# A change to a kernel

A Trainium2 kernel in raw Bass. Each change is traced through the code before it is run; then its result is given, and at the end why.

## The inputs

From the reference program:

~~~python
D_MODEL = 1024
BATCH = 1
SEQ = 512
DEPTH = 2
GRID_W = 64
CTX_LEN = 256
N_MIXERS = 3
N_MOD = 9
EPS = 1e-6
ROPE_BASE = 10000.0
D_FF = 128 * ((8 * D_MODEL + 3 * 128 - 1) // (3 * 128))
MLA_HEADS = D_MODEL // 128
MLA_NOPE = 128
MLA_ROPE = 64
MLA_V = 128
MLA_Q_RANK = 3 * D_MODEL // 8
MLA_KV_RANK = D_MODEL // 4
Q_BLOCK = 128
RET_HEADS = D_MODEL // 256
RET_DK = 256
RET_DV = 512
RET_CHUNK = 128
S5_GROUP = 16
S5_GROUPS = D_MODEL // S5_GROUP
S5_STATE = 64
S5_CHUNK = 128
DT_MIN = 1e-3
DT_MAX = 1e-1
N_MLA = (DEPTH + N_MIXERS - 1) // N_MIXERS
N_RET = (DEPTH + N_MIXERS - 2) // N_MIXERS
N_S5 = (DEPTH + N_MIXERS - 3) // N_MIXERS
kernel_name = 'hybrid_mla_retention_s5_dit'
~~~

The reference program's inputs, by name, type and shape:

~~~text
x: float32 [1, 512, 1024]
c: float32 [1, 1024]
ctx: float32 [1, 256, 1024]
c_ctx: float32 [1024]
ada_w: float32 [2, 1024, 9216]
ada_b: float32 [2, 9216]
norm_g: float32 [2, 3, 1024]
ffn_w_in: float32 [2, 2, 1024, 5632]
ffn_w_out: float32 [2, 2, 2816, 1024]
mla_w_in: float32 [1, 1024, 704]
mla_q_norm: float32 [1, 384]
mla_kv_norm: float32 [1, 256]
mla_w_uq: float32 [1, 384, 1536]
mla_w_ukv: float32 [1, 256, 2048]
mla_q_gain: float32 [1, 192]
mla_k_gain: float32 [1, 192]
mla_w_o: float32 [1, 1024, 1024]
ret_w_in: float32 [1, 1024, 6144]
ret_log1m_gamma: float32 [1, 2, 4]
ret_gn_gain: float32 [1, 2048]
ret_w_o: float32 [1, 2048, 1024]
s5_lam_re: float32 [0, 2, 64, 64]
s5_lam_im: float32 [0, 2, 64, 64]
s5_log_dt: float32 [0, 2, 64]
s5_b_re: float32 [0, 2, 64, 64, 16]
s5_b_im: float32 [0, 2, 64, 64, 16]
s5_c_re: float32 [0, 2, 64, 16, 64]
s5_c_im: float32 [0, 2, 64, 16, 64]
s5_d: float32 [0, 1024]
s5_glu_w: float32 [0, 1024, 2048]
s5_glu_b: float32 [0, 2048]
~~~

## The kernel

This version passes the check below. Parts that the changes do not touch are left out, as marked.

~~~python
from contextlib import ExitStack, contextmanager
import numpy as np
import concourse.bass as bass
from concourse import mybir
F32 = mybir.dt.float32
F32R = mybir.dt.float32r
ACT = mybir.ActivationFunctionType
ALU = mybir.AluOpType
AX_X = mybir.AxisListType.X
P = 128
D = 1024
KD = D // P
S, L = 512, 256
T = S + L
D_FF = P * ((8 * D + 3 * P - 1) // (3 * P))
BLOCKS = D_FF // (2 * P)
UNIT = 2048
N_MOD = 9
EPS = 1e-6
HEADS, NOPE, ROPE, DV = 8, 128, 64, 128
# ... lines 21 to 23 left out
FFN_UNITS = 3 * BLOCKS
MLA_PRE_UNITS, MLA_PAIR_UNITS, RET_UNITS = 3, 4, 8
N_UNITS = 4 * FFN_UNITS + MLA_PRE_UNITS + MLA_PAIR_UNITS * PAIRS + RET_UNITS * RET_HEADS
# ... lines 27 to 37 stand in the diff
A_BANKS = (1, 4, 6)
B_BANKS = (2, 5, 3, 5)
W_BANKS = (0, 3, 2, 5)
FIRST_CTX = ((2, 0, 5, L), (6, 0, 7, L))
# ... lines 42 to 53 stand in the diff
        self.n, self.i, self.per = {}, None, {}
    def ahead(self, sem, n):
        k = self.n.get(sem.name, 0) + n
        if self.i is None or not self.per.get(sem.name):
            return k
        return self.i * self.per[sem.name] + k
    def next(self, sem, n=1):
        v = self.ahead(sem, n)
        self.n[sem.name] = self.n.get(sem.name, 0) + n
        return v
    @contextmanager
    def loop(self, eng, times, per):
        before = dict(self.n)
        self.per = {s.name: v for s, v in per.items()}
        with eng.Fori(0, times) as i:
            self.i = i
            yield i
        took = {k: v - before.get(k, 0) for k, v in self.n.items() if v != before.get(k, 0)}
        assert took == self.per, f"an iteration takes {took}"
# ... lines 73 to 79 stand in the diff
        def sem(name):
            return ctx.enter_context(nc.semaphore(name))
        ps = ctx.enter_context(nc.psum_tensor("ps", [P, 8, 512], F32))
        h = sb("h", [P, KD, T])
        xnh = sb("xnh", [P, KD, T], F32R)
        xnl = sb("xnl", [P, KD, T], F32R)
        raw = sb("raw", [P, 2, UNIT])
        wh = sb("wh", [P, 2, UNIT], F32R)
        wl = sb("wl", [P, 2, UNIT], F32R)
# ... lines 89 to 95 stand in the diff
        lg = sb("lg", [P, 5, 8])
        row = sb("row", [P, 3, 2])
        eps = sb("eps", [P, 1])
        table = sb("table", [P, 1])
        def v(name):
# ... lines 101 to 115 stand in the diff
        ckvn = sb("ckvn", [P, 2, 2, T], F32R, mla_mem)
        krr = sb("krr", [P, 2, T], F32R, mla_mem)
# ... lines 118 to 143 left out
        loaded, x_loaded = sem("loaded"), sem("x_loaded")
        raw_full = [sem(f"raw_full{s}") for s in range(2)]
        w_hi = [sem(f"w_hi{s}") for s in range(2)]
# ... lines 147 to 152 stand in the diff
        sq_done, sq_added, ms_full, std_done = sem("sq_done"), sem("sq_added"), sem("ms_full"), sem("std_done")
        rms_ready, rms_full = sem("rms_ready"), sem("rms_full")
        prod_done, xn_hi, xn_ready = sem("prod_done"), sem("xn_hi"), sem("xn_ready")
        glu_full, silu_done, hid_done = sem("glu_full"), sem("silu_done"), sem("hid_done")
        hid_hi, hid_ready = sem("hid_hi"), sem("hid_ready")
        y_full, y_added = sem("y_full"), sem("y_added")
        item_full, item_sq, item_ms, item_std = sem("item_full"), sem("item_sq"), sem("item_ms"), sem("item_std")
        item_inv, item_rms = sem("item_inv"), sem("item_rms")
        item_v, item_swapped, item_rot = sem("item_v"), sem("item_swapped"), sem("item_rot")
        item_hi, item_ready = sem("item_hi"), sem("item_ready")
        v_full, v_hi, v_ready = sem("v_full"), sem("v_hi"), sem("v_ready")
        s_full, max_done, exp_done, p_done = sem("s_full"), sem("max_done"), sem("exp_done"), sem("p_done")
        pt_full, pt_hi, pt_ready = sem("pt_full"), sem("pt_hi"), sem("pt_ready")
# ... lines 166 to 170 left out
        sc_full, sc_val, sc_hi, sc_ready = sem("sc_full"), sem("sc_val"), sem("sc_hi"), sem("sc_ready")
        osum_ready, mu_full, cen_done = sem("osum_ready"), sem("mu_full"), sem("cen_done")
        vsq_done, vsq_added, var_full, rstd_done = sem("vsq_done"), sem("vsq_added"), sem("var_full"), sem("rstd_done")
        g_full, g_silu, g_val, g_hi, g_ready = sem("g_full"), sem("g_silu"), sem("g_val"), sem("g_hi"), sem("g_ready")
        stored = sem("stored")
        def two_tiles(bank):
            return ps[:, bank, :].rearrange("p (t e) -> p t e", t=2)
        def mod_col(layer, which):
            a = (layer * N_MOD + which) * KD
            return mods[:, a:a + KD, :]
        block = ctx.enter_context(nc.Block())
        @block.sync
        def _(sp):
# ... lines 184 to 192 stand in the diff
                    sp.dma_start(raw[:, s, :], weights[bass.ds(i * 2 + (2 + s), 1)].rearrange("u p e -> (u p) e")
                                 ).then_inc(raw_full[s], 16)
            if N_UNITS % 2:
                sp.wait_ge(w_ready[0], c.next(w_ready[0]))
                sp.dma_start(raw[:, 0, :], weights[N_UNITS - 1]).then_inc(raw_full[0], 16)
            c.next(y_added, 1 + 3 * KD * (BLOCKS + 1) + 2 * KD * PAIRS + KD * (2 * RET_HEADS + 1) + KD * (BLOCKS - 1))
            for m in range(KD):
                sp.wait_ge(y_added, c.next(y_added))
                sp.dma_start(out[m], h[:, m, 0:S]).then_inc(stored, 16)
            sp.wait_ge(stored, 16 * KD)
# ... lines 203 to 219 stand in the diff
            c.next(xn_ready, 2 * KD)
# ... lines 221 to 230 stand in the diff
        @block.tensor
        def _(pe):
            c = Count()
            mm = nc.tensor.matmul
            def three(dst, lhs, rhs, first, last, rows=slice(0, P)):
                mm(dst, lhs[1][rows], rhs[0][rows], start=first, stop=False)
                mm(dst, lhs[0][rows], rhs[1][rows], start=False, stop=False)
                return mm(dst, lhs[0][rows], rhs[0][rows], start=False, stop=last)
            def w(s, a, n=P):
                return wh[:, s, a:a + n], wl[:, s, a:a + n]
            def xn(k, a, n):
                return xnh[:, k, a:a + n], xnl[:, k, a:a + n]
# ... lines 243 to 248 left out
            def spread(banks, inv, n_tok, halves=1):
                n, m = n_tok // 4, P // halves
                for i in range(halves):
                    for g in range(4):
                        col = 2 * g + i
# ... lines 254 to 260 left out
            def norm_sums(i, parts=STREAMS):
                t0, n = parts[i]
                pe.wait_ge(sq_added, c.next(sq_added, SUMS))
                quarter_sums(7, L + P * i, ssum[:, t0:t0 + n], n, True, False)
                pe.wait_ge(sq_done, c.next(sq_done, KD))
                quarter_sums(7, L + P * i, act_buf[:, 0, t0:t0 + n], n, False, True).then_inc(ms_full, 1)
            def norm_spread(i, parts=STREAMS):
                n = parts[i][1] // 4
                pe.wait_ge(rms_ready, c.next(rms_ready))
                for g in range(4):
                    ins = mm(ps[:, 6 + i, g * n:g * n + n], quarter[:, 2 * g:2 * g + 1].to_broadcast([P, P]),
                             rms[:, P * i:P * i + n], start=True, stop=True)
                ins.then_inc(rms_full, 1)
            def last_y(y, parts=STREAMS):
                for m in range(KD):
                    if m == 2:
                        pe.wait_ge(y_added, c.ahead(y_added, 0))
                    if m >= 3:
                        pe.wait_ge(y_added, c.next(y_added))
                    y(m, parts[0], A_BANKS[m % 3], 0).then_inc(y_full, 1)
                for m in range(KD):
                    if m == 6:
                        pe.wait_ge(y_added, c.ahead(y_added, 3 + 4))
                    y(m, parts[1], B_BANKS[m // 2], L * (m % 2)).then_inc(y_full, 1)
                    if m == 1:
                        norm_sums(0, parts)
# ... lines 287 to 293 stand in the diff
                    for k in range(KD):
                        if fresh:
                            pe.wait_ge(xn_ready, c.next(xn_ready))
                        ins = three(ps[:, bank, col:col + n], w(s, k * 256 + half * P), xn(k, t0, n), k == 0, k == KD - 1)
                    return ins
                def up(j, s, y_left=None):
                    pe.wait_ge(w_ready[s], c.next(w_ready[s]))
                    pe.wait_ge(hid_done, c.next(hid_done))
                    groups = [(1, 3 * j + 1, 0, STREAMS[0]), (0, 3 * j, 0, STREAMS[0])] + \
                        [(0, 3 * j + 2, 0, STREAMS[1]), (1, 3 * j + 2, L, STREAMS[1])] * (n_streams - 1)
                    for g, (half, bank, col, part) in enumerate(groups):
                        if g == 1 and y_left is not None:
# ... lines 306 to 311 stand in the diff
                    for k in range(KD):
                        pe.wait_ge(xn_ready, c.next(xn_ready))
                        for half, bank in ((1, 1), (0, 0)):
                            three(ps[:, bank, 0:n], w(s0, k * 256 + half * P), xn(k, t0, n), k == 0, k == KD - 1)
                    pe.wait_ge(w_ready[s1], c.next(w_ready[s1]))
                    chain(1, s1, 4, 0, parts[0])
# ... lines 318 to 333 stand in the diff
                    for m in range(KD):
                        if m in (1, 2):
                            pe.wait_ge(hid_done, c.ahead(hid_done, m))
                        if m >= 3:
                            pe.wait_ge(y_added, c.next(y_added))
                        for i, (t0, n) in enumerate(streams):
                            for kk in range(2):
                                ins = three(ps[:, Y_SETS[m % 3][i], 0:n], w(s, kk * D + m * P),
# ... lines 342 to 348 stand in the diff
                    up(1, s1)
                    down(0, s0)
                    up(0, s1, y_left=3)
# ... lines 352 to 354 left out
                pe.wait_ge(w_ready[s0], c.next(w_ready[s0]))
# ... lines 356 to 365 left out
                else:
                    for m in range(KD):
                        if m < 2:
                            pe.wait_ge(y_added, c.ahead(y_added, m - 1))
                        if m >= 3:
                            pe.wait_ge(y_added, c.next(y_added))
# ... lines 372 to 381 stand in the diff
                    for k in range(ks):
                        ins = three(ps[:, sets[n_item % 3][i], 0:n], lhs(k), rhs(k, t0, n), k == 0, k == ks - 1)
                ins.then_inc(item_full, 1)
            def item_sum(bank, at=L, first=True, last=True, mat=ones):
                pe.wait_ge(item_sq, c.next(item_sq))
                quarter_sums(bank, at, sqb, T, first, last, mat).then_inc(item_ms, 1)
# ... lines 388 to 429 left out
            slot = s1
# ... lines 431 to 660 left out
        def _(act):
            c = Count()
            fn = nc.scalar.activation
            def split_hi(s, n=UNIT):
                act.wait_ge(raw_full[s], c.next(raw_full[s], 16))
                fn(wh[:, s, 0:n], raw[:, s, 0:n], ACT.Copy).then_inc(w_hi[s], 1)
            def c_silu():
                act.wait_ge(c_full, c.next(c_full, 16))
                fn(c_act[:], c_act[:], ACT.Silu).then_inc(c_ready, 1)
# ... lines 670 to 677 left out
            def sqrt_table():
                fn(table[:], eps[:], ACT.Sqrt)
# ... lines 680 to 685 left out
            def norm_hi(i, m, layer, k, parts=STREAMS):
                t0, n = parts[i]
                act.wait_ge(prod_done, c.next(prod_done))
                fn(xnh[:, m, t0:t0 + n], act_buf[:, m % 2, t0:t0 + n], ACT.Identity,
                   bias=mod_col(layer, 3 * k)[:, m, (t0 == S):(t0 == S) + 1]).then_inc(xn_hi, 1)
# ... lines 691 to 717 left out
            def ffn(n_streams, slot, after=None, load_c=False, last=False):
                n_tok = (S, T)[n_streams - 1]
                def up(j, par, s, first=False, refill=True):
                    act.wait_ge(glu_full, c.next(glu_full))
                    a, a_at = FIRST_CTX[j][0:2] if first else (3 * j + 2, 0)
# ... lines 723 to 734 left out
                def down(s, refill=True):
                    act.wait_ge(y_full, c.next(y_full, KD))
                    if refill:
                        split_hi(s)
# ... lines 739 to 744 left out
                def body(refill=True):
                    up(0, 1, s0)
                    up(1, 1, s1)
                    down(s0)
                    up(0, 0, s1)
                    up(1, 0, s0, refill=refill)
                    down(s1, refill=refill)
                per = {glu_full: 4, hid_ready: 4, hid_done: 4, y_full: 16, raw_full[0]: 48, raw_full[1]: 48}
# ... lines 753 to 762 left out
                act.wait_ge(hid_ready, c.next(hid_ready, 2))
                c.next(y_added, KD * (BLOCKS - 1))
# ... lines 765 to 792 stand in the diff
                act.wait_ge(item_full, c.next(item_full))
                if n_ready:
# ... lines 795 to 800 left out
                fn(sqb[:, S:T], ps[:, sets[n_item % 3][1], 0:L], ACT.Square).then_inc(item_sq, 1)
# ... lines 802 to 832 left out
            slot = s1
            tiles = [(hh, q) for hh in range(2) for q in (4, 5, 0, 1, 2, 3)]
            def exponent(n, hh, q):
# ... lines 836 to 839 left out
                fn(nrm[:, e, cols[0]:cols[1]], flat[:, cols[0]:cols[1]], ACT.Exp, bias=row[:, 0, b:b + 1],
                   accum_out=row[:, 1, b:b + 1]).then_inc(exp_done, 1)
# ... lines 842 to 964 left out
        def _(dve):
            c = Count()
            tt, ts, stt = nc.vector.tensor_tensor, nc.vector.tensor_scalar, nc.vector.scalar_tensor_tensor
            def split_lo(s, n=UNIT):
                dve.wait_ge(w_hi[s], c.next(w_hi[s]))
                tt(wl[:, s, 0:n], raw[:, s, 0:n], wh[:, s, 0:n].bitcast(F32), ALU.subtract).then_inc(w_ready[s], 1)
            def step(ins):
                ins.then_inc(dve_step, 1)
                dve.wait_ge(dve_step, c.next(dve_step))
            def ada_unit(s, half):
                dve.wait_ge(ada_full[s], c.next(ada_full[s], 16))
                for t in range(2):
                    w = adaw[:, s, t * D:t * D + D]
                    for j, prod in enumerate((ada_prod[:, t, :], w)):
                        ins = nc.vector.tensor_tensor_reduce(
                            out=prod, in0=w, in1=c_act[:, j, :], scale=1.0, scalar=0.0, op0=ALU.mult, op1=ALU.add,
# ... lines 981 to 995 stand in the diff
                g0 = _cols["norm_g"][0] + (layer * 3 + k) * 2 * KD
                gain = vec[:, g0:g0 + 2 * KD].rearrange("p (k j) -> p k j", j=2)
                step(stt(out=coef[:, 0, :, :], in0=mod_col(layer, 3 * k + 1), scalar=1.0, in1=gain,
                         op0=ALU.add, op1=ALU.mult))
            def add_square(m, part):
                t0, n = part
                dve.wait_ge(sq_done, c.next(sq_done, 2 if m == 1 else 1))
                if m > 1:
                    dve.wait_ge(sq_added, c.next(sq_added))
                tt(ssum[:, t0:t0 + n], ssum[:, t0:t0 + n], act_buf[:, (m - 1) % 2, t0:t0 + n], ALU.add).then_inc(sq_added, 1)
                if m == SUMS:
                    c.next(sq_added)
                    c.next(sq_done)
# ... lines 1009 to 1012 left out
            def normed(i, layer, k, parts=STREAMS, early=None):
# ... lines 1014 to 1016 left out
                shift = mod_col(layer, 3 * k)
# ... lines 1018 to 1044 left out
            def last_y(layer, k, s, parts=STREAMS, early=None):
# ... lines 1046 to 1057 left out
                split_lo(s)
                for m in (4, 6) if early is not None else (6,):
                    add_pair(m, parts[1], banks)
                for m in range(1, KD - 1):
                    add_square(m, parts[1])
                inverse_rms(1, parts)
                gate_coefs(layer, k)
                normed(1, layer, k, parts)
            def add_y(m, n_streams, n_y=None):
                n_y = m if n_y is None else n_y
                dve.wait_ge(y_full, c.next(y_full))
                for i, (t0, n) in enumerate(STREAMS[:n_streams]):
                    bank = Y_SETS[n_y % 3][i]
# ... lines 1071 to 1077 stand in the diff
                        split_lo(s)
                    b, b_at = FIRST_CTX[j][2:4] if first else (3 * j + 2, L)
                    dve.wait_ge(silu_done, c.next(silu_done))
                    ins = tt(act_buf[:, j, 0:S], act_buf[:, j, 0:S], ps[:, 3 * j + 1, :], ALU.mult)
                    if n_streams == 2:
                        ins = tt(act_buf[:, j, S:T], act_buf[:, j, S:T], ps[:, b, b_at:b_at + L], ALU.mult)
                    ins.then_inc(hid_done, 1)
                    dve.wait_ge(hid_hi, c.next(hid_hi))
                    tt(hidl[:, par, j, 0:n_tok], act_buf[:, j, 0:n_tok], hidh[:, par, j, 0:n_tok].bitcast(F32),
# ... lines 1087 to 1126 stand in the diff
                    down(s0, s1)
                    up(0, 0, s1)
                    up(1, 0)
                    down(None, s0)
                if last:
                    down(None)
# ... lines 1133 to 1138 stand in the diff
            step(ts(vec[:, a:b], vec[:, a:b], (NOPE + ROPE) ** -0.5, None, ALU.mult))
            dve.wait_ge(lg_step, c.next(lg_step))
            ts(lg[:, 1, :], lg[:, 0, :], -1.0, 1.0, ALU.mult, ALU.add).then_inc(lg_step, 1)
            dve.wait_ge(lg_step, c.next(lg_step, 2))
            step(ts(lg[:, 3, :], lg[:, 1, :], 1.0, None, ALU.is_equal))
            stt(out=lg[:, 4, :], in0=lg[:, 1, :], scalar=-1.0, in1=lg[:, 3, :], op0=ALU.add, op1=ALU.add)
            step(tt(lg[:, 2, :], lg[:, 2, :], lg[:, 3, :], ALU.add))
            step(nc.vector.reciprocal(lg[:, 4, :], lg[:, 4, :]))
# ... lines 1147 to 1170 stand in the diff
            def inverse():
                dve.wait_ge(item_std, c.next(item_std))
# ... lines 1173 to 1208 left out
            slot = s1
# ... lines 1210 to 1286 left out
            with c.loop(dve, PAIRS - 1, {item_std: 5, item_hi: 5, item_swapped: 1, v_hi: 3, s_full: 12, exp_done: 12,
                                         pt_hi: 12, o_hi: 4, y_full: 16, w_hi[0]: 2, w_hi[1]: 2, item_rms: 5,
# ... lines 1289 to 1296 stand in the diff
            gn0 = _cols["gn"][0]
            def head(i, last=False):
                def at(n):
# ... lines 1300 to 1305 left out
                ts(rt_flat[:, 0:640], dist[:, 256:DIST_W], -float(S), nlgb, ALU.add, ALU.mult).then_inc(dec_done, 1)
# ... lines 1307 to 1342 left out
                for jc in range(7):
                    if jc < 6:
# ... lines 1345 to 1347 left out
                        table = dec_flat[:, 384 - P * jc:384 - P * jc + S] if jc < 4 else \
# ... lines 1349 to 1405 left out
def _chunks(w, n_out):
    i, o = w.shape
    return w.reshape(i // P, P, o // n_out, n_out).transpose(2, 1, 0, 3).reshape(o // n_out, P, -1)
# ... lines 1409 to 1415 left out
def _ffn_units(w_in, w_out):
    a, b = _chunks(w_in[:, :D_FF], P), _chunks(w_in[:, D_FF:], P)
    up = np.concatenate([a.reshape(-1, P, KD, P), b.reshape(-1, P, KD, P)], 3).reshape(-1, P, UNIT)
    down = _rows(w_out, 2)
# ... lines 1420 to 1435 left out
def _ret_units(w_in, w_o):
    hdk, hdv = RET_HEADS * RET_DK, RET_HEADS * RET_DV
    u = _chunks(w_in, 256)
    q, k, val, gate = u[:4], u[4:8], u[8:16], u[16:24]
# ... lines 1440 to 1447 left out
def _tables():
    mats = np.zeros((P, N_MATS), np.float32)
    mats[:, 2 * P:2 * P + 32] = 1.0
    mats[:64, 2 * P + 32:2 * P + 48] = mats[64:, 2 * P + 48:2 * P + 64] = 1.0
# ... lines 1452 to 1459 stand in the diff
    sign = np.where((np.arange(64) & 16) == 0, -1.0, 1.0).astype(np.float32)[:, None]
    rope = np.stack([np.cos(ang), np.sin(ang) * sign], 1)
    rope = np.concatenate([rope, rope], 0).astype(np.float32)
# ... lines 1463 to 1466 left out
def kernel(**inputs):
# ... lines 1468 to 1475 left out
    units += _ret_units(a["ret_w_in"][0], a["ret_w_o"][0])
    units += _ffn_units(fi[1, 1], fo[1, 1])
# ... lines 1478 to 1484 stand in the diff
        return np.repeat(col(x), 2, axis=1)
# ... lines 1486 to 1498 stand in the diff
    args = [nc.dram_tensor(k, t.shape, F32, kind="ExternalInput").ap() for k, t in arrays.items()]
    out = nc.dram_tensor("out", (KD, P, S), F32, kind="ExternalOutput").ap()
# ... lines 1501 to 1503 left out
~~~

## The check

Each version is built for the chip and then run in the instruction-level simulator with its race detector on. The run must end, and the outputs must be finite and agree with the reference within bounds. A version can fail by a data race, a semaphore race, a deadlock, NaN or inf, wrong values, a read of memory that it has not written, or a refusal by the build. The simulator fills memory that was never written with NaN and refuses most reads of bytes that still belong to an earlier tile.

## Change 1, to the kernel above

~~~diff
--- before.py
+++ after.py
@@ -27,11 +27,10 @@
 ADA_UNITS = 2 * N_MOD * D // 256
 ADA_PER = 2
 ADA_0 = 2 * D // 256
-ADA_GATE = D // 256
-ADA_LOOP = ADA_PER * (BLOCKS // 2)
-ADA_1 = ADA_0 + 2 * ADA_GATE + 2 * ADA_LOOP
-ADA_2 = ADA_1 + ADA_PER + 2 * ADA_LOOP
-assert ADA_2 + 2 * ADA_PER + ADA_LOOP == ADA_UNITS
+ADA_BODY = 2 * ADA_PER
+ADA_1 = ADA_0 + (1 + BLOCKS // 2) * ADA_BODY
+ADA_2 = ADA_1 + (1 + BLOCKS // 2) * ADA_BODY
+assert ADA_2 + (BLOCKS // 2 - 1) * ADA_BODY == ADA_UNITS
 Y_SETS = ((6, 7), (0, 2), (3, 5))
 STREAMS = ((0, S), (S, L))
 HALVES = ((0, L), (L, L))
@@ -42,12 +41,12 @@
 SUMS = KD - 2
 _cols = {}
 _at = 0
-for _name, _n in (("ada_b", 2 * N_MOD * KD), ("norm_g", 6 * KD * 2), ("q_norm", 3), ("kv_norm", 2),
+for _name, _n in (("c", KD * 2), ("ada_b", 2 * N_MOD * KD), ("norm_g", 6 * KD * 2), ("q_norm", 3), ("kv_norm", 2),
                   ("qg_nope", 1), ("qg_rope", 1), ("kg_nope", 1), ("kg_rope", 1), ("gn", 16), ("log1m", 8)):
     _cols[_name] = (_at, _at + _n)
     _at += _n
 N_VEC = _at
-N_MATS = 2 * P + 72
+N_MATS = 2 * P + 74
 DIST_W = 896
 class Count:
     def __init__(self):
@@ -73,7 +72,7 @@
         for k, v in took.items():
             self.n[k] = before.get(k, 0) + v * times
         self.i, self.per = None, {}
-def build(nc, weights, ada, c_rows, vecs, consts, x_in, rope_mla, rope_ret, dist_in, out):
+def build(nc, weights, ada0, ada, c_rows, vecs, consts, x_in, rope_mla, rope_ret, dist_in, out):
     with ExitStack() as ctx:
         def sb(name, shape, dt=F32, where=ctx):
             return where.enter_context(nc.sbuf_tensor(name, shape, dt))
@@ -89,7 +88,8 @@
         mats = sb("mats", [P, N_MATS])
         swap, ident = mats[:, 0:P], mats[:, P:2 * P]
         ones, ones64 = mats[:, 2 * P:2 * P + 32], mats[:, 2 * P + 32:2 * P + 64]
-        quarter = mats[:, 2 * P + 64:N_MATS]
+        pick = mats[:, 2 * P + 64:2 * P + 66]
+        quarter = mats[:, 2 * P + 66:N_MATS]
         vec = sb("vec", [P, N_VEC])
         mods = sb("mods", [P, 2 * N_MOD * KD, 2])
         coef = sb("coef", [P, 2, KD, 2])
@@ -101,15 +101,22 @@
             a, b = _cols[name]
             return vec[:, a:b]
         ffn_mem = ExitStack()
-        hidh = sb("hidh", [P, 2, 2, T], F32R, ffn_mem)
-        hidl = sb("hidl", [P, 2, 2, T], F32R, ffn_mem)
         act_buf = sb("act_buf", [P, 2, T], F32, ffn_mem)
         ssum = sb("ssum", [P, T], F32, ffn_mem)
         rms = sb("rms", [P, T // 4], F32, ffn_mem)
+        start_mem = ExitStack()
+        c_col = sb("c_col", [P, KD, 32], F32, start_mem)
+        ada_rows = sb("ada_rows", [P, 2, 256], F32, start_mem)
+        start_mem.close()
+        c_act = sb("c_act", [P, 2, D], F32, ffn_mem)
+        start_mem = ExitStack()
+        ada_w = sb("ada_w", [P, ADA_0, UNIT], F32, start_mem)
+        start_mem.close()
+        hidh = sb("hidh", [P, 2, 2, T], F32R, ffn_mem)
+        hidl = sb("hidl", [P, 2, 2, T], F32R, ffn_mem)
         adaw = sb("adaw", [P, 2, UNIT], F32, ffn_mem)
-        c_act = sb("c_act", [P, 2, D], F32, ffn_mem)
         ada_prod = sb("ada_prod", [P, 2, D], F32, ffn_mem)
-        ada_sum = sb("ada_sum", [P, 2 * ADA_PER, 2], F32, ffn_mem)
+        ada_sum = sb("ada_sum", [P, 3 * ADA_PER, 2], F32, ffn_mem)
         ffn_mem.close()
         mla_mem = ExitStack()
         cqn = sb("cqn", [P, 2, 3, T], F32R, mla_mem)
@@ -147,6 +154,9 @@
         w_ready = [sem(f"w_ready{s}") for s in range(2)]
         ada_full = [sem(f"ada_full{s}") for s in range(2)]
         ada_used, ada_evac = sem("ada_used"), sem("ada_evac")
+        ada0_full, ada0_sum, ada0_row = sem("ada0_full"), sem("ada0_sum"), sem("ada0_row")
+        ada0_psum, ada0_evac = sem("ada0_psum"), sem("ada0_evac")
+        c_set, ctx_loaded = sem("c_set"), sem("ctx_loaded")
         c_full, c_ready = sem("c_full"), sem("c_ready")
         tab_full = sem("tab_full")
         dve_step = sem("dve_step")
@@ -184,9 +194,12 @@
             c = Count()
             sp.dma_start(vec[:], vecs).then_inc(loaded, 16)
             sp.dma_start(mats[:], consts).then_inc(loaded, 16)
-            sp.dma_start(h[:], x_in).then_inc(x_loaded, 16)
-            for s in range(2):
-                sp.dma_start(raw[:, s, :], weights[s]).then_inc(raw_full[s], 16)
+            sp.dma_start(h[:, :, 0:S], x_in[:, :, 0:S]).then_inc(x_loaded, 16)
+            for u in range(ADA_0):
+                sp.dma_start(ada_w[:, u, :], ada0[u]).then_inc(ada0_full, 16)
+                if u in (1, 3):
+                    sp.dma_start(raw[:, u // 2, :], weights[u // 2]).then_inc(raw_full[u // 2], 16)
+            sp.dma_start(h[:, :, S:T], x_in[:, :, S:T]).then_inc(ctx_loaded, 16)
             with c.loop(sp, (N_UNITS - 2) // 2, {w_ready[0]: 1, w_ready[1]: 1}) as i:
                 for s in range(2):
                     sp.wait_ge(w_ready[s], c.next(w_ready[s]))
@@ -203,17 +216,19 @@
         @block.gpsimd
         def _(pool):
             c = Count()
-            pool.dma_start(c_act[:].rearrange("p j d -> p (j d)"), c_rows).then_inc(c_full, 16)
-            for s in range(2):
-                pool.dma_start(adaw[:, s, :], ada[s]).then_inc(ada_full[s], 16)
             def ada_loop(first, times):
                 with c.loop(pool, times, {ada_used: 2}) as i:
-                    for j in range(2):
-                        s = (first + j) % 2
+                    for s in range(2):
                         pool.wait_ge(ada_used, c.next(ada_used))
-                        pool.dma_start(adaw[:, s, :], ada[bass.ds(i * 2 + (first + j), 1)].rearrange("u p e -> (u p) e")
+                        pool.dma_start(adaw[:, s, :], ada[bass.ds(i * 2 + (first + s), 1)].rearrange("u p e -> (u p) e")
                                        ).then_inc(ada_full[s], 16)
-            mid = ADA_1
+            def ada_start(first):
+                pool.dma_start(c_act[:].rearrange("p j d -> p (j d)"), c_rows).then_inc(c_full, 16)
+                for s in range(2):
+                    pool.dma_start(adaw[:, s, :], ada[first + s]).then_inc(ada_full[s], 16)
+            pool.wait_ge(ada0_psum, ADA_0 // 2)
+            ada_start(0)
+            mid = ADA_1 - ADA_0
             assert mid % 2 == 0 and ADA_UNITS % 2 == 0
             ada_loop(2, (mid - 2) // 2)
             c.next(ada_used, 2)
@@ -221,10 +236,8 @@
             pool.wait_ge(xn_ready, c.next(xn_ready, 2 * KD))
             pool.dma_start(cs[:], rope_mla).then_inc(tab_full, 16)
             pool.wait_ge(xn_ready, c.next(xn_ready, 2 * KD))
-            pool.dma_start(c_act[:].rearrange("p j d -> p (j d)"), c_rows).then_inc(c_full, 16)
-            for s in range(2):
-                pool.dma_start(adaw[:, s, :], ada[mid + s]).then_inc(ada_full[s], 16)
-            ada_loop(mid + 2, (ADA_UNITS - mid - 2) // 2)
+            ada_start(mid)
+            ada_loop(mid + 2, (ADA_UNITS - ADA_0 - mid - 2) // 2)
             pool.wait_ge(xn_ready, c.next(xn_ready, 4 * KD))
             pool.dma_start(cr[:], rope_ret).then_inc(tab_full, 16)
             pool.dma_start(dist[:], dist_in).then_inc(tab_full, 16)
@@ -287,7 +300,7 @@
                     if m == 4:
                         norm_spread(0, parts)
                 c.next(y_added, KD + 3)
-            def ffn(n_streams, slot, parts=STREAMS):
+            def ffn(n_streams, slot, parts=STREAMS, start=False):
                 streams = STREAMS[:n_streams]
                 def chain(half, s, bank, col, part, fresh=False):
                     t0, n = part
@@ -306,6 +319,62 @@
                             pe.wait_ge(y_added, c.next(y_added, y_left))
                         ins = chain(half, s, bank, col, part)
                     ins.then_inc(glu_full, 1)
+                def first_ctx(s0, s1):
+                    t0, n = parts[1]
+                    for j, s in enumerate((s0, s1)):
+                        a, a_at, b, b_at = FIRST_CTX[j] if n_streams == 2 else (3 * j, L, 3 * j + 1, L)
+                        for k in range(KD):
+                            if j == 0:
+                                pe.wait_ge(xn_ready, c.next(xn_ready))
+                            for half, bank, col in ((1, b, b_at), (0, a, a_at)):
+                                ins = three(ps[:, bank, col:col + n], w(s, k * 256 + half * P), xn(k, t0, n),
+                                            k == 0, k == KD - 1)
+                        ins.then_inc(glu_full, 1)
+                def start_ups():
+                    def ada_sums(g):
+                        for u in range(2):
+                            pe.wait_ge(ada0_full, 16 * (2 * g + u + 1))
+                            for k in range(KD):
+                                j = 32 * (k % 4)
+                                ins = mm(ps[j:j + 32, 2, 256 * u:256 * u + 256], c_col[:, k, :],
+                                         ada_w[:, 2 * g + u, k * 256:k * 256 + 256], start=(k < 4), stop=(k >= 4))
+                        ins.then_inc(ada0_sum, 1)
+                    def ada_turn(g):
+                        pe.wait_ge(ada0_row, g + 1)
+                        if g:
+                            pe.wait_ge(ada0_evac, g)
+                        for u in range(2):
+                            for j in range(2):
+                                at = 4 * u + 2 * j
+                                ins = mm(ps[:, 5, at:at + 2], ada_rows[:, u, j * P:j * P + P], pick, start=True, stop=True)
+                        ins.then_inc(ada0_psum, 1)
+                    def steps(j, ks):
+                        if 0 in ks:
+                            pe.wait_ge(w_ready[j], c.next(w_ready[j]))
+                        for k in ks:
+                            if j == 0:
+                                pe.wait_ge(xn_ready, c.next(xn_ready))
+                            for half, bank in ((1, 3 * j + 1), (0, 3 * j)):
+                                three(ps[:, bank, 0:S], w(j, k * 256 + half * P), xn(k, 0, S), k == 0, k == KD - 1)
+                    ada_sums(0)
+                    norm_sums(0)
+                    ada_turn(0)
+                    norm_spread(0)
+                    steps(0, (0, 1))
+                    ada_sums(1)
+                    ada_turn(1)
+                    steps(0, (2, 3))
+                    ada_sums(2)
+                    ada_turn(2)
+                    steps(1, (0, 1, 2, 3))
+                    ada_sums(3)
+                    ada_turn(3)
+                    for k in (4, 6):
+                        for j in range(2):
+                            steps(j, (k, k + 1))
+                    norm_sums(1)
+                    norm_spread(1)
+                    first_ctx(0, 1)
                 def first_ups(s0, s1):
                     pe.wait_ge(w_ready[s0], c.next(w_ready[s0]))
                     t0, n = parts[0]
@@ -318,16 +387,7 @@
                     norm_sums(1, parts)
                     chain(0, s1, 3, 0, parts[0])
                     norm_spread(1, parts)
-                    t0, n = parts[1]
-                    for j, s in enumerate((s0, s1)):
-                        a, a_at, b, b_at = FIRST_CTX[j] if n_streams == 2 else (3 * j, L, 3 * j + 1, L)
-                        for k in range(KD):
-                            if j == 0:
-                                pe.wait_ge(xn_ready, c.next(xn_ready))
-                            for half, bank, col in ((1, b, b_at), (0, a, a_at)):
-                                ins = three(ps[:, bank, col:col + n], w(s, k * 256 + half * P), xn(k, t0, n),
-                                            k == 0, k == KD - 1)
-                        ins.then_inc(glu_full, 1)
+                    first_ctx(s0, s1)
                 def down(par, s):
                     pe.wait_ge(w_ready[s], c.next(w_ready[s]))
                     pe.wait_ge(hid_ready, c.next(hid_ready, 2))
@@ -342,7 +402,10 @@
                                             (hidh[:, par, kk, t0:t0 + n], hidl[:, par, kk, t0:t0 + n]), kk == 0, kk == 1)
                         ins.then_inc(y_full, 1)
                 s0, s1 = slot, 1 - slot
-                first_ups(s0, s1)
+                if start:
+                    start_ups()
+                else:
+                    first_ups(s0, s1)
                 per = {w_ready[0]: 3, w_ready[1]: 3, hid_done: 4, y_added: 16, hid_ready: 4}
                 with c.loop(pe, BLOCKS // 2, per):
                     up(0, s0, y_left=0)
@@ -372,10 +435,9 @@
                         y(m, STREAMS[0], Y_SETS[m % 3][0], 0).then_inc(y_full, 1)
                 return 1 - slot
             pe.wait_ge(loaded, 32)
+            pe.wait_ge(c_set, 2)
             c.next(y_added)
-            norm_sums(0)
-            norm_spread(0)
-            slot = ffn(2, 0)
+            slot = ffn(2, 0, start=True)
             sets = ((0, 1), (2, 3), (4, 5))
             def project(n_item, lhs, rhs, ks):
                 for i, (t0, n) in enumerate(STREAMS):
@@ -765,28 +827,37 @@
                 last_y(*after, s0)
                 return 1 - slot
             act.wait_ge(loaded, 32)
+            act.wait_ge(c_set, 1)
             act.wait_ge(dve_step, c.next(dve_step))
-            c_silu()
+            fn(c_col[:, :, 0:2], v("c").rearrange("p (k j) -> p k j", j=2), ACT.Silu).then_inc(c_set, 1)
             fn(lg[:, 0, :], v("log1m"), ACT.Exp).then_inc(lg_step, 1)
             act.wait_ge(lg_step, c.next(lg_step, 2))
             fn(lg[:, 2, :], lg[:, 1, :], ACT.Ln).then_inc(lg_step, 1)
             c.next(lg_step)
+            def ada_copy(g):
+                act.wait_ge(ada0_sum, g + 1)
+                fn(ada_rows[:].rearrange("p u e -> p (u e)"), ps[:, 2, :], ACT.Copy).then_inc(ada0_row, 1)
+            sqrt_table()
             act.wait_ge(x_loaded, 16)
             c.next(y_added)
             for m in range(KD):
                 square(m, STREAMS[0], False)
-            sqrt_table()
-            split_hi(0)
-            split_hi(1)
+            ada_copy(0)
             norm_root(0)
-            for m in range(KD):
-                norm_hi(0, m, 0, 0)
+            for g in range(KD // 2):
+                if g:
+                    ada_copy(g)
+                for m in (2 * g, 2 * g + 1):
+                    norm_hi(0, m, 0, 0)
+                if g < 2:
+                    split_hi(g)
+            act.wait_ge(ctx_loaded, 16)
             for m in range(KD):
                 square(m, STREAMS[1], False)
             norm_root(1)
             for m in range(KD):
                 norm_hi(1, m, 0, 0)
-            slot = ffn(2, 0, (0, 1))
+            slot = ffn(2, 0, (0, 1), load_c=True)
             s0, s1 = slot, 1 - slot
             sets = ((0, 1), (2, 3), (4, 5))
             def item_square(n_item, row, n_ready=0):
@@ -981,15 +1052,28 @@
                             accum_out=ada_sum[:, 2 * half + t, j:j + 1])
                 ins.then_inc(ada_used, 1)
                 dve.wait_ge(ada_used, c.next(ada_used))
-            def ada_pair(chunk):
-                for s in range(ADA_PER):
-                    ada_unit(s, s)
+            def ada_out(half, unit, n):
                 b0 = _cols["ada_b"][0]
-                n = 2 * ADA_PER
-                at = slice(chunk, chunk + n) if isinstance(chunk, int) else bass.ds(chunk, n)
+                at = slice(2 * unit, 2 * unit + n) if isinstance(unit, int) else bass.ds(2 * unit, n)
                 bias = vec[:, b0:b0 + 2 * N_MOD * KD].rearrange("p (k j) -> p k j", j=1)[:, at, :]
-                tt(mods[:, at, :], ada_sum[:], bias.to_broadcast([P, n, 2]), ALU.add).then_inc(ada_evac, 1)
+                tt(mods[:, at, :], ada_sum[:, 2 * half:2 * half + n, :], bias.to_broadcast([P, n, 2]), ALU.add
+                   ).then_inc(ada_evac, 1)
                 dve.wait_ge(ada_evac, c.next(ada_evac))
+            def ada_pair(unit, s):
+                for j in range(2):
+                    ada_unit((s + j) % 2, j)
+                ada_out(0, unit, 4)
+            def ada_quarter(s, q):
+                if q == 0:
+                    dve.wait_ge(ada_full[s], c.next(ada_full[s], 16))
+                t, j = q // 2, q % 2
+                w = adaw[:, s, t * D:t * D + D]
+                ins = nc.vector.tensor_tensor_reduce(
+                    out=(ada_prod[:, t, :], w)[j], in0=w, in1=c_act[:, j, :], scale=1.0, scalar=0.0, op0=ALU.mult, op1=ALU.add,
+                    accum_out=ada_sum[:, 4 + t, j:j + 1])
+                if q == 3:
+                    ins.then_inc(ada_used, 1)
+                    dve.wait_ge(ada_used, c.next(ada_used))
             def gate_coefs(layer, k):
                 step(ts(coef[:, 1, :, :], mod_col(layer, 3 * k + 2), 0.5 if k != 1 else 1.0, None, ALU.mult))
             def coefs(layer, k):
@@ -1071,7 +1155,7 @@
                     ins = stt(out=h[:, m, t0:t0 + n], in0=ps[:, bank, 0:n], scalar=coef[:, 1, m, i:i + 1],
                               in1=h[:, m, t0:t0 + n], op0=ALU.mult, op1=ALU.add)
                 ins.then_inc(y_added, 1)
-            def ffn(n_streams, slot, after=None, ada_halves=0, ada_first=0, ada_before=(0, 0), gate=False, new_c=False, last=False):
+            def ffn(n_streams, slot, after=None, ada_first=None, ada_early=False, last=False):
                 n_tok = (S, T)[n_streams - 1]
                 def up(j, par, s=None, first=False):
                     if first:
@@ -1087,40 +1171,52 @@
                        ALU.subtract).then_inc(hid_ready, 1)
                     if s is not None and not first:
                         split_lo(s)
-                def down(s, s_mid=None):
+                def down(s, s_mid=None, unit=None):
                     for m in range(KD):
                         add_y(m, n_streams)
                         if m == 3 and s_mid is not None:
                             split_lo(s_mid)
+                        if unit is not None and m % 2:
+                            ada_quarter(unit % 2, m // 2)
                     if s is not None:
                         split_lo(s)
+                    if unit is not None:
+                        ada_out(2, unit, 2)
                 s0, s1 = slot, 1 - slot
                 at = ada_first
-                for j, n_units in enumerate(ada_before):
+                for j in range(2):
                     up(j, 0, (s0, s1)[j], first=True)
-                    for g in range(0, n_units, ADA_PER):
-                        if new_c and at == ada_first:
+                    if ada_early:
+                        if j == 0:
                             dve.wait_ge(c_ready, c.next(c_ready))
-                        ada_pair(2 * at)
+                        ada_pair(at, at % 2)
                         at += ADA_PER
-                    if gate and j == 0:
-                        gate_coefs(0, 0)
+                if ada_first == ADA_0:
+                    gate_coefs(0, 0)
+                def body(first=None, pairs=None, extra=None):
+                    up(0, 1, s0)
+                    if pairs is not None:
+                        ada_pair(pairs, 0)
+                    up(1, 1)
+                    down(s0, s1, unit=extra)
+                    up(0, 0, s1)
+                    if pairs is not None:
+                        ada_pair(pairs + ADA_PER, 0)
+                    elif extra is not None:
+                        ada_pair(extra + 1, (extra + 1) % 2)
+                    up(1, 0)
+                    down(s1, s0, unit=None if extra is None else extra + 3)
                 per = {silu_done: 4, hid_hi: 4, w_hi[0]: 3, w_hi[1]: 3, y_full: 16}
-                if ada_halves:
-                    per.update({ada_full[0]: 16 * ada_halves, ada_full[1]: 16 * ada_halves, ada_used: ADA_PER * ada_halves,
-                                ada_evac: ada_halves})
-                stride = 2 * ADA_PER * ada_halves
-                with c.loop(dve, BLOCKS // 2 - (1 if last else 0), per) as i:
-                    up(0, 1, s0)
-                    if ada_halves:
-                        ada_pair(i * stride + 2 * at)
-                    up(1, 1)
-                    down(s0, s1)
-                    up(0, 0, s1)
-                    if ada_halves == 2:
-                        ada_pair(i * stride + 2 * (at + ADA_PER))
-                    up(1, 0)
-                    down(s1, s0)
+                if ada_first is None:
+                    with c.loop(dve, BLOCKS // 2 - (1 if last else 0), per):
+                        body()
+                else:
+                    body(extra=at if ada_early else None)
+                    at += ADA_BODY if ada_early else 0
+                    per.update({ada_full[0]: 32, ada_full[1]: 32, ada_used: 4, ada_evac: 2})
+                    assert at % 2 == 0
+                    with c.loop(dve, BLOCKS // 2 - 1, per) as i:
+                        body(pairs=i * ADA_BODY + at)
                 if last:
                     up(0, 1, s0)
                     up(1, 1)
@@ -1133,6 +1229,7 @@
                 else:
                     last_y(*after, s0)
                 return 1 - slot
+            nc.vector.memset(c_col[:], 0.0).then_inc(c_set, 1)
             step(nc.vector.memset(eps[:], EPS))
             dve.wait_ge(loaded, 32)
             a, b = _cols["qg_nope"][0], _cols["qg_rope"][1]
@@ -1147,24 +1244,42 @@
             step(tt(lg[:, 2, :], lg[:, 2, :], lg[:, 4, :], ALU.mult))
             step(tt(lg[:, 2, :], lg[:, 2, :], lg[:, 0, :], ALU.mult))
             step(ts(lg[:, 1, :], lg[:, 2, :], -1.0, None, ALU.mult))
-            assert ADA_0 == KD
-            dve.wait_ge(c_ready, c.next(c_ready))
             nc.vector.memset(table[:], 0.0).then_inc(y_added, 1)
-            for g in range(0, ADA_0, ADA_PER):
-                ada_pair(2 * g)
-                for m in range(g + 1, g + 3):
-                    if m <= SUMS:
-                        add_square(m, STREAMS[0])
-            split_lo(0)
-            split_lo(1)
-            coefs(0, 0)
+            def ada_first(g):
+                b0, g0 = _cols["ada_b"][0], _cols["norm_g"][0]
+                dve.wait_ge(ada0_psum, g + 1)
+                to = mods[:, 0:2 * KD, :].rearrange("p (w k) j -> p w k j", w=2)[:, :, 2 * g:2 * g + 2, :]
+                bias = vec[:, b0:b0 + 2 * KD].rearrange("p (w k j) -> p w k j", w=2, j=1)[:, :, 2 * g:2 * g + 2, :]
+                tt(to, ps[:, 5, 0:8].rearrange("p (w k j) -> p w k j", w=2, k=2), bias.to_broadcast([P, 2, 2, 2]), ALU.add
+                   ).then_inc(ada0_evac, 1)
+                dve.wait_ge(ada0_evac, g + 1)
+                gain = vec[:, g0 + 4 * g:g0 + 4 * g + 4].rearrange("p (k j) -> p k j", j=2)
+                step(stt(out=coef[:, 0, 2 * g:2 * g + 2, :], in0=mods[:, KD + 2 * g:KD + 2 * g + 2, :], scalar=1.0, in1=gain,
+                         op0=ALU.add, op1=ALU.mult))
+            for m in range(1, SUMS + 1):
+                add_square(m, STREAMS[0])
             inverse_rms(0)
-            normed(0, 0, 0)
+            dve.wait_ge(rms_full, c.next(rms_full))
+            shift = mod_col(0, 0)
+            for g in range(KD // 2):
+                ada_first(g)
+                if g:
+                    dve.wait_ge(xn_ready, c.next(xn_ready, 2))
+                for m in (2 * g, 2 * g + 1):
+                    stt(out=act_buf[:, m % 2, 0:S], in0=h[:, m, 0:S], scalar=coef[:, 0, m, 0:1], in1=ps[:, 6, :],
+                        op0=ALU.mult, op1=ALU.mult).then_inc(prod_done, 1)
+                for m in (2 * g, 2 * g + 1):
+                    dve.wait_ge(xn_hi, c.next(xn_hi))
+                    stt(out=xnl[:, m, 0:S], in0=act_buf[:, m % 2, 0:S], scalar=shift[:, m, 0:1],
+                        in1=xnh[:, m, 0:S].bitcast(F32), op0=ALU.add, op1=ALU.subtract).then_inc(xn_ready, 1)
+                if g < 2:
+                    split_lo(g)
+            c.next(xn_ready, 2)
             for m in range(1, SUMS + 1):
                 add_square(m, STREAMS[1])
             inverse_rms(1)
             normed(1, 0, 0)
-            slot = ffn(2, 0, (0, 1), 2, ADA_0, (ADA_GATE, ADA_GATE), gate=True)
+            slot = ffn(2, 0, (0, 1), ADA_0, True)
             s0, s1 = slot, 1 - slot
             sets = ((0, 1), (2, 3), (4, 5))
             gate_cols = {n: v(n) for n in ("q_norm", "kv_norm", "qg_nope", "qg_rope", "kg_nope", "kg_rope")}
@@ -1289,8 +1404,8 @@
                                          dve_step: 1 + 12}):
                 pair()
             pair(last=True)
-            slot = ffn(2, slot, (1, 0), 2, ADA_1, (0, ADA_PER), new_c=True)
-            slot = ffn(2, slot, (1, 1), 1, ADA_2, (ADA_PER, ADA_PER))
+            slot = ffn(2, slot, (1, 0), ADA_1, True)
+            slot = ffn(2, slot, (1, 1), ADA_2)
             s0, s1 = slot, 1 - slot
             dve.wait_ge(tab_full, 48)
             c.next(o_full, 4 * PAIRS)
@@ -1452,8 +1567,10 @@
     for p in range(P):
         mats[p ^ 16, p] = 1.0
         mats[p, P + p] = 1.0
+        if p % 32 < 2:
+            mats[p, 2 * P + 64 + p % 32] = 1.0
         if p % 16 == 0:
-            mats[p, 2 * P + 64 + p // 16] = 1.0
+            mats[p, 2 * P + 66 + p // 16] = 1.0
     pos = np.arange(S)
     a_row, a_col = _angles(pos // 64, 32), _angles(pos % 64, 32)
     ang = np.concatenate([a_row, a_row, a_col, a_col], 1).T
@@ -1478,7 +1595,8 @@
     weights = np.stack(units)
     assert weights.shape == (N_UNITS, P, UNIT)
     ada = np.concatenate([a["ada_w"][i].T.reshape(-1, 2, P, D) for i in range(2)])
-    ada = ada.transpose(0, 2, 1, 3).reshape(ADA_UNITS, P, UNIT)
+    ada = ada.transpose(0, 2, 1, 3).reshape(ADA_UNITS, P, UNIT)[ADA_0:]
+    ada0 = _chunks(a["ada_w"][0][:, :2 * D], 256).reshape(2, ADA_0 // 2, P, UNIT).transpose(1, 0, 2, 3).reshape(ADA_0, P, UNIT)
     def col(x):
         return x.reshape(-1, P).T
     def twice(x):
@@ -1486,13 +1604,13 @@
     c_rows = np.broadcast_to(np.stack([a["c"][0], a["c_ctx"]]).reshape(1, 2 * D), (P, 2 * D))
     qg, kg = a["mla_q_gain"][0], a["mla_k_gain"][0]
     vecs = np.concatenate([
-        col(a["ada_b"]), twice(a["norm_g"]), col(a["mla_q_norm"][0]), col(a["mla_kv_norm"][0]),
+        np.stack([col(a["c"][0]), col(a["c_ctx"])], 2).reshape(P, -1), col(a["ada_b"]), twice(a["norm_g"]), col(a["mla_q_norm"][0]), col(a["mla_kv_norm"][0]),
         col(qg[:NOPE]), col(np.concatenate([qg[NOPE:]] * 2)), col(kg[:NOPE]), col(np.concatenate([kg[NOPE:]] * 2)),
         col(a["ret_gn_gain"][0]), np.broadcast_to(a["ret_log1m_gamma"][0].reshape(1, 8), (P, 8))], 1)
     assert vecs.shape == (P, N_VEC)
     x = np.concatenate([a["x"][0], a["ctx"][0]], 0).T.reshape(KD, P, T).transpose(1, 0, 2)
     mats, rope, ret, dist = _tables()
-    arrays = {"weights": weights, "ada": ada, "c_rows": c_rows, "vecs": vecs, "consts": mats, "x_in": x, "rope_mla": rope,
+    arrays = {"weights": weights, "ada0": ada0, "ada": ada, "c_rows": c_rows, "vecs": vecs, "consts": mats, "x_in": x, "rope_mla": rope,
               "rope_ret": ret, "dist_in": dist}
     arrays = {k: np.ascontiguousarray(t) for k, t in arrays.items()}
     nc = _bacc.Bacc("TRN2", target_bir_lowering=False, num_devices=1)
~~~

### Trace

1. Hunks in order.
 - Constants: ADA_BODY, ADA_1, ADA_2, a `c` column block in `vec`, N_MATS + 2.
 - `build` gains `ada0`; `mats` gains `pick`.
 - SBUF: `c_col` and `ada_rows` lie under `c_act`. `ada_w` lies under `hidh`, `hidl`, `adaw`, `ada_prod`, `ada_sum` and beyond.
 - New semaphores: `ada0_*`, `c_set`, `ctx_loaded`.
 - SP: `h` is loaded in two parts, with eight `ada_w` DMAs on `ada0_full` between them.
 - Pool: `ada_start` follows `ada0_psum` 4.
 - PE: `start_ups` on banks 2, 5, 0, 1, 3, 4; `first_ctx` is factored out.
 - ACT: Silu into `c_col`, `ada_copy`, new order, `load_c=True`.
 - DVE: `ada_out`, `ada_pair`, `ada_quarter`, ffn body, `ada_first(g)`.
 - Host: `pick` entries, `ada[ADA_0:]`, `ada0`, `c` in `vecs`.

2. Constants. D_FF = 2816, BLOCKS = 11, BLOCKS // 2 = 5, ADA_UNITS = 72, ADA_0 = 8. ADA_1 = 8 + 24 = 32, ADA_2 = 56, and 56 + 16 = 72, so the assert holds.

3. Space, in bytes per partition. `h`, `xnh`, `xnl`: 73728. `raw`, `wh`, `wl`: 49152. With 32-byte padding, `mats` is 1344, `vec` (289 columns) 1184, `mods` 1152, `coef` 128, `lg` 160, and `row`, `eps`, `table` 96. Sum 126944. `act_buf`, `ssum`, `rms` add 9984, `c_act` 8192, `ada_w` 65536, giving 210656. The usable size is about 212,800, so the start layout fits by about 2,200.

4. Do the overlays collide? `c_act` and `adaw` are loaded after `pool.wait_ge(ada0_psum, ADA_0 // 2)`, that is 4. The fourth increment sits on the last matmul of `ada_turn(3)`, after every read of `ada_w`, `c_col` and `ada_rows`. `hidh` is written after a `glu_full`, which PE issues later still. No collision.

5. PSUM bank 2. Steps k = 0..3 start quadrants 0..3 and k = 4..7 add to them. The start for u = 1 clears written-bits of the bank, but the u = 0 columns are complete and keep their data. `ada_sums(1)` overwrites bank 2 only after `ada_turn(0)` waited for `ada0_row` 1, so ACT's read is finished. Stationary `c_col[:, k, :]` has 32 columns, which matches 32 output partitions; columns 2..31 are zero by the memset, awaited through `c_set`.

6. Bank 5. `ada_turn(g)` waits `ada0_evac` g before writing. `pick` has ones at p % 32 = 0 and 1, so it adds the four quadrants. The column 4u + 2j + stream matches "(w k j)", and `ada0` alternates shift chunk g with scale chunk g. `first_ctx` reuses banks 2 and 5 after stream 1's `xn_ready`, which DVE raises after its fourth evacuation.

7. Start order by hand.
 - ACT copies g = 0 after `ada0_sum` 1, then runs `norm_root(0)`.
 - DVE g = 0 yields `xn_ready` 2 and `w_ready[0]` 1.
 - PE `steps(0, (0, 1))` needs exactly those, then `ada_sums(1)` feeds ACT's copy 1.
 - DVE g = 1 yields `xn_ready` 4 and `w_ready[1]`, enough for `steps(0, (2, 3))` and `steps(1, (0, 1, 2, 3))`.
 - g = 3: PE issues `ada_turn(3)` before waiting for `xn_ready` 5, which g = 2 supplies.
 No cycle appears. `act_buf` slot reuse at m = 2 is held by `xn_hi` and by `dve.wait_ge(xn_ready, c.next(xn_ready, 2))`.

8. Split `h` load. ACT waits `ctx_loaded` 16 before stream 1 squares, and DVE's reads follow through `sq_done`. Both parts are covered.

9. DVE units. ffn 1: pairs 8 and 10 (the pair call is under `if ada_early`, for both j), so `gate_coefs(0, 0)` finds units 8..11. The peeled body takes 12, then 13 and 14, then 15, with slots 0, 1, 0, 1. Four loop trips take 16..31. ffn 2 takes 32..55 and ffn 3 takes 56..71. Per trip `ada_full` is 32 each, `ada_used` 4, `ada_evac` 2, matching `per`. Pool sends local units 0..23 and then 24..63, also matching.

10. `ada_quarter`: q = 0 reads w and writes `ada_prod`, q = 1 overwrites w in place, q = 2 and 3 do the same for t = 1. The last raises `ada_used`, which is awaited before `ada_out(2, unit, 2)` reads rows 4 and 5. Vector issue is strict FIFO and the wait covers the read-after-write.

11. DVE now waits for `c_ready` after `up(0)`, where ffn 2 formerly waited after `up(1)`. Where ACT calls `c_silu` inside `ffn` is in left-out lines, so whether it precedes ACT's wait for the second `hid_done` cannot be settled.

12. What does each `ada0_full` wait prove? SP issues, with no wait between them, `sp.dma_start(ada_w[:, u, :], ada0[u]).then_inc(ada0_full, 16)` for u = 0..7. All eight can be in flight on one semaphore. PE runs `pe.wait_ge(ada0_full, 16 * (2 * g + u + 1))`, so the thresholds are 16, 32, ..., 128.
 At g = 0, u = 0 the value 16 can be reached by, say, 15 engine increments of DMA 0 plus one of DMA 1. The Trainium skill's DMA page states this case: with two DMAs in flight on one semaphore, a wait for the k-th multiple can pass before DMA k has fully landed, and completion is not FIFO per issuing engine. It asks for one semaphore per in-flight slot.

13. Does another line order the DMAs? The raw DMAs between them use `raw_full` and SP waits for nothing there. PE's earlier waits are `loaded` 32 and `c_set` 2, neither tied to `ada_w`. Only the final threshold 128 is the full sum. By contrast `loaded` is waited at its full 32, while `raw_full` and `ada_full` have one semaphore per slot. Nothing closes the suspicion for thresholds 16 to 112; the matmul reading `ada_w[:, 0, ...]` is not ordered after its own DMA either.

14. Weighing. The SBUF overlays, PSUM handoffs, unit counts and start sequence close. The position of `c_silu` stays unseen. The visible fault is the shared `ada0_full`, met at PE's first wait on it, before ACT or DVE reaches its ffn code. It is a wait that increments of different DMAs can meet, and the unordered read of `ada_w` follows from it. The forecast is a semaphore race report; a pass would need the detector to take DMAs of one queue as completing in order.

Verdict before the run: it fails with a semaphore race (chance of passing: 22 in 100).

### Result

The version failed with a data race.

~~~text
RaceCondition: Single-core race (core 0)
WRITE(table) without proper synchronization with prior op WRITE(table) which is Activation instruction #4, but this WRITE is only synchronized with Activation instructions through #3.
Prior Instruction I-8130 : ACT Activation out=[dt.float32@table_set:[[1, 128], [1, 1]]] in=[dt.float32@eps_set:[[1, 128], [1, 1]], 0, 1, 0] func=ActivationFunctionType.Sqrt 
Current Instruction I-9760 : DVE Memset wait:S[dve_step]>=8 out=[dt.float32@table_set:[[1, 128], [1, 1]]] mode=Const constant=0  update:S[y_added]++1
~~~

## Trying a fix

The message pairs two writes of `table`. On ACT, Silu, Exp and Ln are instructions 1 to 3, and the moved `sqrt_table()` is 4. DVE's memset of `table` at `dve_step` 8 knows ACT only through Ln, by `lg_step`. ACT's bare `c.next(y_added)` waits for nothing. Before, the Sqrt followed the squares, whose left-out body likely waited on DVE work issued after that memset. Moving the Sqrt line set the race off. The repair needs an edge between memset and Sqrt: ACT can wait for the memset's own `y_added` increment and keep the early table load. No other printed `table` write has this slip. Separately, step 12's shared `ada0_full` is a real second hazard, so each of its eight unthrottled DMAs gets its own semaphore.

~~~diff
--- before.py
+++ after.py
@@ -155,5 +155,6 @@
         ada_full = [sem(f"ada_full{s}") for s in range(2)]
         ada_used, ada_evac = sem("ada_used"), sem("ada_evac")
-        ada0_full, ada0_sum, ada0_row = sem("ada0_full"), sem("ada0_sum"), sem("ada0_row")
+        ada0_full = [sem(f"ada0_full{u}") for u in range(ADA_0)]
+        ada0_sum, ada0_row = sem("ada0_sum"), sem("ada0_row")
         ada0_psum, ada0_evac = sem("ada0_psum"), sem("ada0_evac")
         c_set, ctx_loaded = sem("c_set"), sem("ctx_loaded")
@@ -197,5 +198,5 @@
             sp.dma_start(h[:, :, 0:S], x_in[:, :, 0:S]).then_inc(x_loaded, 16)
             for u in range(ADA_0):
-                sp.dma_start(ada_w[:, u, :], ada0[u]).then_inc(ada0_full, 16)
+                sp.dma_start(ada_w[:, u, :], ada0[u]).then_inc(ada0_full[u], 16)
                 if u in (1, 3):
                     sp.dma_start(raw[:, u // 2, :], weights[u // 2]).then_inc(raw_full[u // 2], 16)
@@ -334,5 +335,5 @@
                     def ada_sums(g):
                         for u in range(2):
-                            pe.wait_ge(ada0_full, 16 * (2 * g + u + 1))
+                            pe.wait_ge(ada0_full[2 * g + u], 16)
                             for k in range(KD):
                                 j = 32 * (k % 4)
@@ -838,7 +839,7 @@
                 act.wait_ge(ada0_sum, g + 1)
                 fn(ada_rows[:].rearrange("p u e -> p (u e)"), ps[:, 2, :], ACT.Copy).then_inc(ada0_row, 1)
+            act.wait_ge(y_added, c.next(y_added))
             sqrt_table()
             act.wait_ge(x_loaded, 16)
-            c.next(y_added)
             for m in range(KD):
                 square(m, STREAMS[0], False)
~~~

ACT now starts the Sqrt only after the memset has completed. The memset needs Exp and Ln, both issued earlier on ACT, so no cycle arises, and `y_added` counts stay unchanged. Each `ada_w` read follows exactly 16 increments of its own DMA. Seven more semaphores should fit, although some declarations are unseen. The main remaining risk is the unseen place of `c_silu` against DVE's earlier `c_ready` wait, or another fault hidden by this early stop. Chance of passing: 73 in 100.

The patched version read memory that it had not written, or went out of bounds.

~~~text
RuntimeError: Attempt to read data for sbuf tensor mods (id: 14) accessed memory that's uninitialized
~~~

### A second try, on top of the first

The race on `table` is gone and another fault it hid shows. The message names `mods` but no instruction, so the site is recounted. `ada_out` writes two columns per unit, and the first ffn ends before unit `ADA_1` = 32, leaving columns 0 to 63. `gate_coefs(0, 2)` reads `mod_col(0, 8)`, columns 64 to 71, units 32 to 35. The printed `last_y` calls `gate_coefs(layer, k)`; attention's end likely reaches it with (0, 2), before the second ffn's early pairs fill them. The old `ADA_1` was 36; the new constant set it off. The gate must be built after those pairs and before the first `down`. Guarding `gate_coefs` covers unseen callers too. Units 44 to 47, 56 to 59 and 68 to 71 precede the gates of layer 1.

~~~diff
--- before.py
+++ after.py
@@ -1076,6 +1076,7 @@
                     ins.then_inc(ada_used, 1)
                     dve.wait_ge(ada_used, c.next(ada_used))
-            def gate_coefs(layer, k):
-                step(ts(coef[:, 1, :, :], mod_col(layer, 3 * k + 2), 0.5 if k != 1 else 1.0, None, ALU.mult))
+            def gate_coefs(layer, k, late=False):
+                if (layer, k) != (0, 2) or late:
+                    step(ts(coef[:, 1, :, :], mod_col(layer, 3 * k + 2), 0.5 if k != 1 else 1.0, None, ALU.mult))
             def coefs(layer, k):
                 g0 = _cols["norm_g"][0] + (layer * 3 + k) * 2 * KD
@@ -1193,6 +1194,6 @@
                         ada_pair(at, at % 2)
                         at += ADA_PER
-                if ada_first == ADA_0:
-                    gate_coefs(0, 0)
+                if ada_early:
+                    gate_coefs(0, 0 if ada_first == ADA_0 else 2, late=True)
                 def body(first=None, pairs=None, extra=None):
                     up(0, 1, s0)
~~~

The second ffn evaluates units 32 to 35 in its two early pairs, then builds the gate before its first `add_y`, so every column read is written. The `dve_step` total is unchanged, since one step only moves later, outside the loops. Shift and scale for (0, 2) need columns 48 to 63, which exist. Remaining risks are an unseen caller that needed the removed wait, a `mods` read elsewhere, and faults in the later phases. Chance of passing: 80 in 100.

The patched version passed the check.

The pass bears out the unwritten `mods` columns and the guess, at left-out lines, that attention's end calls `gate_coefs` for (0, 2). The last patch cures that fault, and the first run's race stays gone. The `ada0_full` split was never run alone, so no run shows whether the check would have reported the shared semaphore. ACT's Sqrt gives up its overlap with DVE's setup steps before the memset. Step 11's `c_silu` placement caused no deadlock. The patched version was not run on a chip.

## Why change 1 failed

The deciding rule is the message's own: two engines' writes of the same bytes need a synchronization between them, even when nobody wants the value. Before the change, ACT reached Sqrt after squares whose buffer reuse, in left-out lines, likely waits on `sq_added`, which DVE raises only after the memset.

The second rule is the check's: with few exceptions, no read may come before the write of its bytes. A larger `ADA_1` had put the gate's units inside the first ffn.

On a chip the `table` pair likely harms nothing: no printed line reads that SBUF tensor, a dummy output for the Sqrt table load. The early gate read is different: its values scale what `add_y` adds to `h`, so unwritten `mods` would give wrong results.

The trace in hindsight. Step 7 traced the start handoffs but never listed the writers of `table`, and step 1 noted only a "new order" on ACT. Step 14 then counted the start sequence as closed, which was false, and forecast a report on `ada0_full`, which the run did not give. Comparing the last waits on both engines before their writes of `table` would have shown the missing edge.

Steps 12 and 13 hold as a hazard. Among DMAs on one semaphore, an increment that a wait does not count is safe only when ordered after the wait or after the counted increments; the eight DMAs, spread over engines, give neither. The tries split the semaphore before any run reported it.

Step 9 checked counts but not readers. It noted where each ffn's units fall, and for (0, 0) that the gate finds them, but did not ask the same of (0, 2). The second run showed that fault. Step 11's open point proved harmless.

To carry over. When an instruction moves on one engine or a wait before its neighbour is removed, list every engine's reads and writes of its output, its own engine's and dummy outputs included, and every engine's writes of its inputs (in PSUM, also every other engine's accesses to the same bank and quadrant), and name what orders each pair. When a schedule constant changes, check each reader of the units it postpones.
